# A change to a kernel

A Trainium2 kernel in Tile. Each change is traced through the code before it is run; then its result is given, and at the end why.

## The inputs

From the reference program:

~~~python
D_MODEL = 2048
BATCH = 1
SEQ = 512
DEPTH = 1
MEM_LEN = 256
HEAD_DIM = 64
A_WIDTH = 3 * D_MODEL // 8
A_HEADS = A_WIDTH // HEAD_DIM
A_PATTERNS = ((128, 1), (512, 4), (2048, 16))
B_WIDTH = D_MODEL // 4
B_HEADS = B_WIDTH // HEAD_DIM
BLOCK_Q = 128
C_HEADS = 4
C_VW = 3 * D_MODEL // 8
C_DV = C_VW // C_HEADS
C_DK = C_DV // 2
C_KW = C_HEADS * C_DK
C_GATE_RANK = 16
C_GATE_TAU = 16.0
C_CHUNK = 64
MIX_WIDTH = A_WIDTH + B_WIDTH + C_VW
PROJ_SPLITS = (A_WIDTH, A_WIDTH, A_WIDTH, B_WIDTH, B_WIDTH, B_WIDTH, B_HEADS, C_KW, C_KW, C_VW, C_VW, C_GATE_RANK)
PROJ_WIDTH = sum(PROJ_SPLITS)
CROSS_HEADS = 4
CROSS_DH = 128
CROSS_WIDTH = CROSS_HEADS * CROSS_DH
D_FF = ((8 * D_MODEL // 3 + 127) // 128) * 128
CONV_W = 3
REL_BUCKETS = 32
REL_MAX_DIST = 2048
EPS = 1e-6
kernel_name = 'hybrid_dilated_fox_gla_block'
_drawn_inputs = setup_inputs
def setup_inputs(seed: int = 0) -> dict:
    key = jax.random.key(seed)
    ks = jax.random.split(key, 21)
    def nrm(k, shape, scale):
        return jax.random.normal(k, shape, jnp.float32) * scale
    def gain(k, shape):
        return 1.0 + 0.05 * jax.random.normal(k, shape, jnp.float32)
    return {
        'x': nrm(ks[0], (BATCH, SEQ, D_MODEL), 1.0),
        'mem': nrm(ks[1], (BATCH, MEM_LEN, D_MODEL), 1.0),
        'rel_table': nrm(ks[2], (REL_BUCKETS, A_HEADS), 0.5),
        'mem_norm': gain(ks[3], (D_MODEL,)),
        'norm_final': gain(ks[4], (D_MODEL,)),
        'norm_mix': gain(ks[5], (DEPTH, D_MODEL)),
        'w_in': nrm(ks[6], (DEPTH, D_MODEL, PROJ_WIDTH), D_MODEL ** -0.5),
        'f_bias': 3.0 + nrm(ks[7], (DEPTH, B_HEADS), 0.1),
        'c_gate_w2': nrm(ks[8], (DEPTH, C_GATE_RANK, C_KW), C_GATE_RANK ** -0.5),
        'c_gate_b': nrm(ks[9], (DEPTH, C_KW), 0.1),
        'c_norm': gain(ks[10], (DEPTH, C_DV)),
        'w_out': nrm(ks[11], (DEPTH, MIX_WIDTH, D_MODEL), MIX_WIDTH ** -0.5),
        'norm_cross': gain(ks[12], (DEPTH, D_MODEL)),
        'w_cq': nrm(ks[13], (DEPTH, D_MODEL, CROSS_WIDTH), D_MODEL ** -0.5),
        'w_ckv': nrm(ks[14], (DEPTH, D_MODEL, 2 * CROSS_WIDTH), D_MODEL ** -0.5),
        'w_co': nrm(ks[15], (DEPTH, CROSS_WIDTH, D_MODEL), CROSS_WIDTH ** -0.5),
        'norm_ffn': gain(ks[16], (DEPTH, D_MODEL)),
        'w_up': nrm(ks[17], (DEPTH, D_MODEL, 2 * D_FF), D_MODEL ** -0.5),
        'conv_w': nrm(ks[18], (DEPTH, CONV_W, D_FF), CONV_W ** -0.5),
        'conv_b': nrm(ks[19], (DEPTH, D_FF), 0.02),
        'w_down': nrm(ks[20], (DEPTH, D_FF, D_MODEL), D_FF ** -0.5),
    }
def setup_inputs(seed=0):
    import zlib
    import numpy as np
    out = dict(_drawn_inputs(seed))
    spreads = {}
    factors = {'mem_norm': 7.73,
     'f_bias': 54.48,
     'c_gate_b': 3.45,
     'c_norm': 2.95,
     'norm_cross': 8.0,
     'conv_b': 36.901,
     'norm_ffn': 8.0}
    for name, (base, spread) in spreads.items():
        noise = np.random.default_rng([zlib.crc32(name.encode()), seed]).standard_normal(out[name].shape)
        drawn = base * np.exp(spread * noise) if base else spread * noise
        out[name] = __import__('jax').numpy.asarray(drawn.astype(out[name].dtype))
    for name, factor in factors.items():
        out[name] = (out[name] * factor).astype(out[name].dtype)
    return out
~~~

## The kernel

This version passes the check below. Parts that the changes do not touch are left out, as marked.

~~~python
import math
from collections import deque
from contextlib import ExitStack
import numpy as np
import concourse.bacc as bacc
import concourse.bass as bass
import concourse.tile as tile
from concourse import mybir
from concourse.bass_utils import run_bass_kernel_spmd
F32 = mybir.dt.float32
F32R = mybir.dt.float32r
I32 = mybir.dt.int32
AF = mybir.ActivationFunctionType
ALU = mybir.AluOpType
AX = mybir.AxisListType
P = 128
D = 2048
KT = D // P
S = 512
NT = S // P
MEM = 256
MT = MEM // P
EPS = 1e-6
DH = 64
A_HEADS = 12
B_HEADS = 8
A_PAIRS = A_HEADS // 2
B_PAIRS = B_HEADS // 2
C_HEADS = 4
C_DK = 96
C_DV = 192
RANK = 16
FOUR = 112
TAU = 16.0
X_HEADS = 4
X_DH = 128
D_FF = 5504
FT = D_FF // P
# ... lines 39 to 44 stand in the diff
GROUPS = 7
G_ORDER = (1, 2, 4, 5, 6, 3, 7)
ADDED = (5, 6, 4, 7)
SHIFT = 8
NV = KT // 4
UP_ORDER = (1, 5, 2, 6, 3, 4, 7)
LEVELS = (64, 32, 16, 8, 4, 2, 1)
A_PATTERNS = ((128, 1), (512, 4), (2048, 16))
REL_BUCKETS = 32
REL_MAX_DIST = 2048
NEG = -1e30
COL = (0, 512, 896, 1152)
PAR = 2
PTB = 4
WR = 5
WS = 5
QB = 1
W_G = 4
W_V = 1
W_R = 5
W_VA = 4
W_A = 4
W_VB = 3
W_B = 4
W_O = 6
W_X = 8
WARM = 8
M0 = 8
H0 = 4
H1 = 6
ST = 4
E0 = 14
E1 = 1
W0 = 6
W1 = 12
Q0 = 3
XL = 1
PB = 2
SB = 2
G0 = 3 * P + B_HEADS + RANK
GX = 640
O_QA, O_KA, O_VA = 0, 768, 1536
O_QB, O_KB, O_VB = 2304, 2816, 3328
O_F = 3840
O_QC, O_KC, O_VC, O_RC, O_GL = 3848, 4232, 4616, 5384, 6152
MIX_ORDER = list(range(10, 16)) + list(range(0, 10))
def _units_out(w, cols):
    k, n = w.shape[0] // P, len(cols) // P
    a = w[:, cols].reshape(k // 8, 8, P, n, P)
    return a.transpose(3, 0, 2, 1, 4).reshape(n * (k // 8), P, 8 * P)
def _units_pair(w, c0, c1):
    a = w.reshape(w.shape[0] // 256, 2, P, w.shape[1])
    parts = [a[:, i][:, :, c] for c, i in ((c0, 0), (c1, 0), (c1, 1), (c0, 1))]
    return np.stack([x.transpose(1, 0, 2).reshape(P, -1) for x in parts])
def _units_nat(w, cols):
    a = w[:, cols].reshape(KT // 2, 2, P, len(cols))
    return a.transpose(0, 2, 1, 3).reshape(KT // 2, P, 2 * len(cols))
def _units_quad(w):
    a = w.reshape(FP, 2, P, 8, 2, P)
    b = np.stack([a[:, i, :, :, j] for i, j in ((0, 0), (1, 0), (1, 1), (0, 1))], axis=2)
    both = b[:, :, :, :2].reshape(FP, P, 1024)
    ones = [b[p0:p1, :, :, 2:].transpose(3, 2, 1, 0, 4).reshape(6, 4, P, (p1 - p0) * P) for p0, p1 in FC]
    return both, ones
def _units_wide(w, k0, kn):
    a = w[k0 * P:(k0 + kn) * P].reshape(kn, P, 8, 2, P)
    return a.transpose(2, 1, 3, 0, 4).reshape(8, P, kn * 256)
def _t5_bucket(dist):
    max_exact = REL_BUCKETS // 2
    d = np.maximum(dist, 1).astype(np.float32)
    large = max_exact + (np.log(d / max_exact) / math.log(REL_MAX_DIST / max_exact)
                         * (REL_BUCKETS - max_exact)).astype(np.int32)
    return np.where(dist < max_exact, dist, np.minimum(large, REL_BUCKETS - 1)).astype(np.int32)
def _constants():
    f = np.float32
    d = 511 - np.arange(GX)
    count = np.zeros(GX, np.int64)
    for window, dil in A_PATTERNS:
        count += (d >= 0) & (d % dil == 0) & (d <= window)
    onehot = np.zeros((REL_BUCKETS, GX), f)
    ok = count > 0
# ... lines 125 to 132 left out
    for n, s in enumerate(LEVELS):
# ... lines 134 to 143 left out
def _pack(inp):
# ... lines 145 to 148 left out
    a["xT"] = f["x"][0].T.reshape(KT // 2, 2, P, S).transpose(0, 2, 1, 3)
    a["memT"] = f["mem"][0].T.reshape(KT // 4, 4, P, MEM).transpose(0, 2, 1, 3)
    vecs = [f["norm_mix"][0], f["norm_cross"][0], f["norm_ffn"][0], f["norm_final"], f["mem_norm"]]
    a["gains"] = np.concatenate([v.reshape(KT, P).T for v in vecs], axis=1)
# ... lines 153 to 167 left out
    w_out = f["w_out"][0].reshape(KT, P, D)[MIX_ORDER].reshape(D, D)
# ... lines 169 to 174 left out
    a["w_up"] = np.concatenate([_units_pair(w_up, slice(P * t, P * (t + 1)), slice(D_FF + P * t, D_FF + P * (t + 1)))
# ... lines 176 to 178 left out
    for c, o in enumerate(ones):
        a["w_d1%d" % c] = o
    a["w_dl"] = w_dn[2 * FP * P:].reshape(FK, P, 8, 256).transpose(2, 1, 0, 3).reshape(8, P, FK * 256)
# ... lines 182 to 193 left out
class _Trunk:
    def __init__(self, tc, es, d, out):
        self.tc, self.es, self.nc, self.d, self.out = tc, es, tc.nc, d, out
        nc = tc.nc
        self.con = es.enter_context(tc.tile_pool(name="con", bufs=1))
        self.wp = es.enter_context(tc.tile_pool(name="wp", bufs=1))
        self.mc = es.enter_context(tc.tile_pool(name="mc", bufs=1))
        self.ps = es.enter_context(tc.tile_pool(name="ps", bufs=1, space=bass.MemoryType.PSUM))
# ... lines 202 to 210 left out
        self.gains = con.tile([P, 5 * KT], F32, name="gains")
# ... lines 212 to 217 left out
        for _ in range(WARM):
            nc.tensor.matmul(warm[:, :P], self.ones, self.ones, start=True, stop=True)
        self.eps = con.tile([P, 1], F32, name="eps")
        nc.gpsimd.memset(self.eps, EPS)
# ... lines 222 to 232 left out
    def advance(self, n):
        while n >= 1 and self.bg:
            for g in list(self.bg)[:PAR]:
                if n < 1:
                    break
                try:
                    next(g)
# ... lines 240 to 251 left out
    def acc(self):
        return self.ps.tile([P, S], F32, name="acc", tag="acc", bufs=4)
    def pst(self, tag):
        return self.ps.tile([P, S], F32, name="ps" + tag, tag="att", bufs=4)
    def gain(self, i, k):
        return self.gains[:, i * KT + k:i * KT + k + 1]
    def xslot(self, n=S):
        hi = self.xp.tile([P, n], F32R, name="xhi", tag="xhi", bufs=KT, padded_shape=[P, S])
        lo = self.xp.tile([P, n], F32R, name="xlo", tag="xlo", bufs=KT, padded_shape=[P, S])
# ... lines 261 to 263 left out
        hi, lo = self.xslot(n)
        nc.scalar.activation(hi, src, AF.Copy)
        nc.vector.tensor_tensor(lo, src, hi.bitcast(F32), op=ALU.subtract)
        return hi, lo
    def split_to(self, hi, lo, src, g):
        self.nc.scalar.activation(hi, src, AF.Copy, scale=g)
        self.nc.vector.scalar_tensor_tensor(lo, src, g, hi.bitcast(F32), op0=ALU.mult, op1=ALU.subtract)
# ... lines 271 to 273 left out
        hi = self.wp.tile([P, n], F32R, name="whi", tag="whi", bufs=WS, padded_shape=[P, 512])
        lo = self.wp.tile([P, n], F32R, name="wlo", tag="wlo", bufs=WS, padded_shape=[P, 512])
        nc.scalar.activation(hi, r, AF.Copy)
        nc.vector.tensor_tensor(lo, r, hi.bitcast(F32), op=ALU.subtract)
# ... lines 278 to 280 left out
    def weights(self, src, pieces=1, keep=False, between=None):
        nc = self.nc
        n = src.shape[-1]
        raw = self.wp.tile([P, n], F32, name="wraw", tag="wraw", bufs=WR, padded_shape=[P, 1024])
        for i in range(pieces):
            c = slice(i * n // pieces, (i + 1) * n // pieces)
            nc.sync.dma_start(out=raw[:, c], in_=src[:, c])
# ... lines 288 to 290 left out
        for i in range(2):
            r = raw[:, i * n // 2:(i + 1) * n // 2]
# ... lines 293 to 299 left out
            parts.append((hi, lo))
# ... lines 301 to 304 left out
    def mm3(self, out, lh, ll, rh, rl, start, stop, mark=True, more=False):
        nc = self.nc
        nc.tensor.matmul(out, lh, rh, start=start, stop=False, skip_group_check=more)
        nc.tensor.matmul(out, lh, rl, start=False, stop=False, skip_group_check=more)
        last = nc.tensor.matmul(out, ll, rh, start=False, stop=stop, skip_group_check=more)
        if mark:
            self.last = last
    def out_units(self, src, nt, xs, evac, n=S):
        box = {}
        halves = len(xs) // 8
        def unit(half):
            if half == 0:
                box["ps"] = self.acc()
            w = self.weights(src[nt * halves + half])
            for kk in range(8):
                k = half * 8 + kk
                wh, wl = w(kk * P, P)
                self.mm3(box["ps"][:, :n], wh, wl, xs[k][0], xs[k][1], k == 0, k == len(xs) - 1)
# ... lines 323 to 327 left out
    def nat_units(self, src, u0, xs, tiles, evac, pieces=False, bank=None):
        box = {}
        def unit(u):
            if u == 0:
                box["ps"] = [(bank or self.acc)() for _ in range(tiles)]
# ... lines 333 to 335 left out
            for t in range(tiles):
                for kk in range(2):
                    k = 2 * u + kk
                    wh, wl = w(kk * n, n)
                    tt = slice(t * P, (t + 1) * P)
                    xh, xl = xs(k)
                    o = box["ps"][t][:, :n]
                    self.nc.tensor.matmul(o, xh[:, tt], wh, start=(k == 0), stop=False)
                    self.nc.tensor.matmul(o, xh[:, tt], wl, start=False, stop=False)
                    self.last = self.nc.tensor.matmul(o, xl[:, tt], wh, start=False, stop=(k == KT - 1))
                if t == 1:
                    self.tick()
                if u == KT // 2 - 1:
                    evac(t, box["ps"][t])
        return [lambda u=u: unit(u) for u in range(KT // 2)]
# ... lines 351 to 356 left out
    def stats(self, parts, n, name, pool=None):
        nc = self.nc
        tl = n // P
        ss = self.pst("T")
        for t in range(tl):
            for i, a in enumerate(parts):
                nc.tensor.matmul(ss[:, t:t + 1], a[:, t * P:(t + 1) * P], self.ones[:, 0:1],
                                 start=(i == 0), stop=(i == len(parts) - 1))
        rs = self.con.tile([P, tl], F32, name="rs" + name)
        nc.vector.tensor_scalar(rs, ss[:, :tl], 1.0 / D, EPS, op0=ALU.mult, op1=ALU.add)
# ... lines 367 to 377 left out
    def rms(self, parts, n, R, after=None, eps=EPS):
        ss = self.sums_of(parts, n)
        self.log_table(after or self.high)
        self.root(ss, n, R, *parts, eps=eps)
        return R
    def sums_of(self, parts, n):
        nc = self.nc
        ss = self.pst("T")[:, :n]
        for i, a in enumerate(parts):
# ... lines 387 to 390 left out
            with self.behind():
                nc.tensor.matmul(ss, self.onesr, hi, start=(i == 0), stop=False)
                nc.tensor.matmul(ss, self.onesr, lo, start=False, stop=(i == len(parts) - 1))
        return ss
# ... lines 395 to 397 left out
    def root(self, ss, n, R, r, u, eps=EPS):
        nc = self.nc
        nc.scalar.activation(r, ss, AF.Ln, scale=1.0 / D, bias=self.eps if eps else 0.0)
        nc.scalar.activation(r, r, AF.Exp, scale=-0.5)
        nc.vector.scalar_tensor_tensor(u, ss, D * eps, r, op0=ALU.add, op1=ALU.mult)
        nc.vector.scalar_tensor_tensor(u, u, -0.5 / D, r, op0=ALU.mult, op1=ALU.mult)
        nc.vector.scalar_tensor_tensor(R, u, 1.5, r, op0=ALU.add, op1=ALU.mult)
# ... lines 405 to 421 left out
    def attend(self, qf, kf, e, vv, bias_of, head, mix):
        nc, ab = self.nc, self.ab
        a = slice(DH * e, DH * e + DH)
        o = slice(DH - DH * e, 2 * DH - DH * e)
# ... lines 426 to 441 left out
        def scores(t):
            n = P * (t + 1)
            sc = self.pst("S")
            tt = slice(t * P, n)
# ... lines 446 to 501 left out
    def qk_units(self, src, p, group, xs):
# ... lines 503 to 506 left out
        def evac_k(ps):
# ... lines 508 to 511 left out
            for e in range(2):
                self.bg.append(self.attend(box["q"], box["k"], e, self.vv[group][p],
# ... lines 514 to 528 left out
    def gates(self):
        nc, gl = self.nc, self.pre
        d = self.d
        rows = [slice(o, o + RANK) for o in (0, 32, 64, 96)]
        w2 = gl.tile([FOUR, C_HEADS * C_DK], F32, name="w2")
# ... lines 534 to 537 left out
        fg4 = gl.tile([P, NT, FOUR], F32, name="fg4")
        nc.gpsimd.memset(fg4, 0.0)
        gb = gl.tile([C_DK, C_HEADS], F32, name="gb")
        with self.tc.issue_after(self.begun.ins):
            nc.gpsimd.dma_start(out=gb, in_=d["c_gb"])
        sm = gl.tile([C_DK, S], F32, name="smask")
# ... lines 544 to 548 left out
        w4 = gl.tile([FOUR, C_HEADS * C_DK], F32R, name="w4")
# ... lines 550 to 557 left out
        g4 = gl.tile([FOUR, S], F32R, name="g4")
# ... lines 559 to 562 left out
        for h in range(C_HEADS):
# ... lines 564 to 566 left out
            zs = gl.tile([C_DK, S], F32, name="zs", tag="zs", bufs=1)
# ... lines 568 to 572 left out
    def forget(self):
        nc, gl = self.nc, self.pre
# ... lines 575 to 580 left out
        z = gl.tile([B_HEADS, S], F32, name="fz", tag="zs", bufs=1)
        nc.vector.tensor_scalar(z, tp[:B_HEADS, :], fb, None, op0=ALU.add)
        n = self.neg_log_sigmoid(z, [B_HEADS, S])
        one = gl.tile([B_HEADS, S], F32, name="fone", tag="zs", bufs=1)
        nc.gpsimd.memset(one, 1.0)
        cn = gl.tile([B_HEADS, S], F32, name="cn")
# ... lines 587 to 600 left out
    def rel_bias(self):
        nc, gl = self.nc, self.pre
        two = [slice(0, REL_BUCKETS), slice(REL_BUCKETS, 2 * REL_BUCKETS)]
        oh = gl.tile([2 * REL_BUCKETS, GX], F32, name="oh")
        tb = gl.tile([2 * REL_BUCKETS, A_HEADS], F32, name="tb")
# ... lines 606 to 609 left out
        ohr = gl.tile([2 * REL_BUCKETS, GX], F32R, name="ohr")
        with self.tc.issue_after(self.turn.ins):
            nc.scalar.activation(ohr, oh, AF.Copy)
        tbr = gl.tile([2 * REL_BUCKETS, A_HEADS], F32R, name="tbr")
# ... lines 614 to 616 left out
        ln = gl.tile([A_HEADS, GX], F32, name="ln")
# ... lines 618 to 632 left out
    def gla(self):
        nc, gl = self.nc, self.core
        lm = gl.tile([P, len(LEVELS) * 64 + P], I32, name="lmask")
        nc.scalar.dma_start(out=lm, in_=self.d["c_lmask"])
        nrm = gl.tile([P, 6], F32, name="cnrm")
        nc.scalar.dma_start(out=nrm, in_=self.d["c_nrm"])
        on = [self.gv[:, c, :] for c in range(NT)]
        ss = gl.tile([P, NT, C_HEADS], F32, name="oss")
        def w(name, shape=(C_DK, S), bufs=1):
            return gl.tile(list(shape), F32, name=name, tag=name, bufs=bufs)
        ke = gl.tile([C_DK, S], F32, name="ke")
        nc.gpsimd.memset(ke, 0.0)
        for h in range(C_HEADS):
            q, k, b = self.gq[h], self.gk[h], self.gb[h]
            at = w("at", (P, NT, P), 1)
            nc.gpsimd.memset(at, 0.0)
            for li, s in enumerate(LEVELS):
# ... lines 650 to 681 left out
            for c in range(NT):
                cc = slice(c * P, (c + 1) * P)
# ... lines 684 to 703 left out
            hv = slice(h * C_DV, (h + 1) * C_DV)
            st = None
            for c in range(NT):
                cc = slice(c * P, (c + 1) * P)
# ... lines 708 to 724 left out
                nc.scalar.activation(jk, o[:, :C_DV], AF.Square, accum_out=ss[:, c, h:h + 1])
                yield
        ssf = ss.rearrange("p c h -> p (c h)")
        nc.vector.tensor_scalar(ssf, ssf, 1.0 / C_DV, EPS, op0=ALU.mult, op1=ALU.add)
        nc.gpsimd.tensor_tensor(ssf, ssf, self.mhalf, op=ALU.pow)
        for c in range(NT):
            for h in range(C_HEADS):
                hv = slice(h * C_DV, (h + 1) * C_DV)
                nc.vector.tensor_scalar(on[c][:, hv], on[c][:, hv], ss[:, c, h:h + 1], None, op0=ALU.mult)
# ... lines 734 to 745 left out
    def mixer(self):
# ... lines 747 to 753 left out
        gl = self.pool(es_gl, "gl", "right")
        self.pre = self.pool(es_pre, "pre", "right")
        self.fg = gl.tile([P, NT, B_HEADS + RANK], F32, name="fg")
        self.gq, self.gk, self.gb = [], [], []
        for h in range(C_HEADS):
            for g, n in ((self.gq, "gq"), (self.gk, "gk"), (self.gb, "gb")):
                g.append(gl.tile([C_DK, S], F32, name=n + str(h)))
        self.gv = gl.tile([P, NT, C_HEADS * C_DV], F32, name="gv")
        xs = {}
        parts = [self.pretile([P, S], i) for i in range(2)]
        def xtile(k):
            if k not in xs:
                raw = self.raw_tile(d["xT"], k, S, k == 0)
                xs[k] = self.split_gain(raw, self.gain(0, k))
                self.square(k, raw, parts, lambda n: self.pretile([P, n], 2 + k % 2))
                if k == KT - 1:
# ... lines 770 to 777 left out
        xl = [xs[k] for k in range(KT)]
        def evac_c(dst, scale, j):
            def f(ps):
                for rows, o, h in ((96, 0, j), (32, 96, 3)):
# ... lines 782 to 784 left out
                    if scale is None:
# ... lines 786 to 789 left out
        self.bg.append(self.gates())
        self.bg.append(self.forget())
        self.bg.append(self.rel_bias())
# ... lines 793 to 795 left out
        for j in range(6):
            units = self.out_units(d["w_qkc"], j, xl,
                                   evac_c(self.gq if j < 3 else self.gk, C_DK ** -0.5 if j < 3 else None, j % 3))
# ... lines 799 to 809 left out
        self.bg.append(self.gla())
# ... lines 811 to 832 left out
        self.x1 = [None] * KT
        sqs = self.sqs = [self.con.tile([P, S], F32, name="sq%d" % i, tag="sq%d" % i) for i in range(2)]
        def evac_o(dt):
            def f(ps):
                self.resid(dt, ps, None, sqs, lambda n: self.mp.tile([P, n], F32, name="sqt", tag="sqt", bufs=2))
            return f
        class Lazy:
            def __len__(s):
                return KT
            def __getitem__(s, k):
                return mtile(k)
        units = [self.out_units(d["w_o"], n, Lazy(), evac_o(n)) for n in range(KT)]
# ... lines 845 to 857 left out
        for n in range(4, KT):
            for u in units[n]:
                u()
                if n >= M0:
                    next(mem, None)
        for _ in mem:
            pass
    def memory(self):
# ... lines 866 to 868 left out
        for k in range(KT):
# ... lines 870 to 872 left out
            raw = four[:, k % 4, :]
            hi = mp.tile([P, MEM], F32R, name="mhi%d" % k)
            lo = mp.tile([P, MEM], F32R, name="mlo%d" % k)
            self.mem.append(self.split_to(hi, lo, raw, self.gain(4, k)))
            self.square(k, raw, parts, lambda n: mp.tile([P, n], F32, name="msqt", tag="msqt", bufs=2))
# ... lines 878 to 883 left out
    def resid(self, dt, ps, prev, sqs, tmp=None):
        nc = self.nc
        x1 = self.stream(dt) if prev is None else prev
        if prev is None:
# ... lines 888 to 891 left out
        if sqs is not None:
            self.square(dt, x1, sqs, tmp)
    def raw_tile(self, src, k, n, split=False):
        per = 1024 // n
        if k % per == 0:
            self.raw = self.wp.tile([P, per, n], F32, name="xraw", tag="wraw", bufs=WR, padded_shape=[P, 1024 // n, n])
            if split:
                for i in range(per):
                    self.nc.sync.dma_start(out=self.raw[:, i, :], in_=src[k // per, :, i, :])
            else:
                self.nc.sync.dma_start(out=self.raw, in_=src[k // per])
        return self.raw[:, k % per, :]
    def square(self, dt, x, sqs, tmp):
        nc = self.nc
        if dt < 2:
            nc.gpsimd.tensor_tensor(sqs[dt], x, x, op=ALU.mult)
        else:
# ... lines 909 to 912 left out
            added = eng.tensor_tensor(sqs[dt % 2], sqs[dt % 2], sq, op=ALU.add)
            if eng is nc.gpsimd:
# ... lines 915 to 917 left out
    def cross(self):
# ... lines 919 to 938 left out
        def more(n):
            for k in range(len(hs), min(len(hs) + n, KT)):
                hs.append(self.split_gain(self.x1[k], self.gain(1, k)))
        for i, u in enumerate(first):
            more((i >= H0) + (i >= H1))
            u()
            if i == ST:
                R = self.rms(self.sqs, S, self.con.tile([P, S], F32, name="R", tag="R"))
        more(KT)
# ... lines 948 to 952 left out
        def head(h, qf, t0, tn):
# ... lines 954 to 964 left out
            def scores(t):
                sc = self.pst("S")
                with self.behind():
                    self.mm3(sc[:, :MEM], qh[:, t * P:(t + 1) * P], ql[:, t * P:(t + 1) * P], kh[h], kl[h],
# ... lines 969 to 974 left out
            def turn(t):
# ... lines 976 to 979 left out
                tt = slice(t * P, (t + 1) * P)
# ... lines 981 to 993 left out
            hc = slice(h * X_DH, (h + 1) * X_DH)
            with self.behind():
                for b in range(MT):
                    self.mm3(po[:, :n], vh[b][:, hc], vl[b][:, hc], pth[:, b, :], ptl[:, b, :],
                             b == 0, b == MT - 1, False)
            tk = slice(t0 * P, (t0 + tn) * P)
# ... lines 1000 to 1004 left out
        def evac_q(h, t0, tn):
            tk = slice(t0 * P, (t0 + tn) * P)
            def f(ps):
                qf = cx.tile([P, tn * P], F32, name="cqf", tag="cqf", bufs=2, padded_shape=[P, S])
                nc.vector.scalar_tensor_tensor(qf, ps[:, :tn * P], X_DH ** -0.5, R[:, tk], op0=ALU.mult, op1=ALU.mult)
                self.bg.append(head(h, qf, t0, tn))
# ... lines 1011 to 1015 left out
        ws = [self.weights(d["w_cq"][2 * h + i]) for i in range(2)]
        self.rate = W_X / 2
        for t0 in (0, NT // 2):
            tk = slice(t0 * P, (t0 + NT // 2) * P)
            ps = self.acc()
            for k in range(KT):
                wh, wl = ws[k // 8](k % 8 * P, P)
                self.mm3(ps[:, :S // 2], wh, wl, hs[k][0][:, tk], hs[k][1][:, tk], k == 0, k == KT - 1)
# ... lines 1024 to 1027 left out
        sqs = self.sqs = [self.con.tile([P, S], F32, name="sq%d" % i, tag="sq%d" % i) for i in range(2)]
# ... lines 1029 to 1039 left out
        def put(pool, names):
            for i, s in enumerate(names):
# ... lines 1042 to 1044 left out
        def squares(k):
            for dt in (k, k + 1):
                if dt < 2:
                    nc.scalar.activation(sqs[dt], self.x1[dt], AF.Square)
                else:
                    sq = wx.tile([P, S], F32, name="xsqt", tag="xsqt", bufs=3)
                    nc.scalar.activation(sq, self.x1[dt], AF.Square)
                    nc.gpsimd.dma_start(out=sqs[dt % 2], in_=sq, accum_op=ALU.add)
        ws = [self.weights(d["w_co"][u]) for u in range(2)]
        for u in range(8):
            w = ws[u]
            pss = [self.acc(), self.acc()]
            for half in range(2):
                for k in range(4):
                    wh, wl = w((half * 4 + k) * P, P)
                    self.mm3(pss[half], wh, wl, oT[k][0], oT[k][1], k == 0, k == 3)
# ... lines 1061 to 1063 left out
            if u + 2 < 8:
                ws.append(self.weights(d["w_co"][u + 2]))
# ... lines 1066 to 1081 left out
        pa, pb = self.acc()[:, :HT], self.acc()[:, :HT]
        pc, pe = self.pst("C")[:, :HT], self.pst("E")[:, :HT]
        s1, s5 = [self.con.tile([P, HT], F32, name=n) for n in ("s1", "s5")]
# ... lines 1085 to 1102 left out
        self.inv = [s1, s5]
# ... lines 1104 to 1107 left out
        add = dict(accum_op=ALU.add, max_dma_last_dim=1024)
# ... lines 1109 to 1121 left out
    def down_sums(self):
        d = self.d
        self.two, self.one_sums = {}, {}
        for c, (p0, p1) in enumerate(FC):
# ... lines 1126 to 1154 left out
    def token_sums(self, v, tmp, place):
        nc = self.nc
        y = []
        for e in range(2):
# ... lines 1159 to 1162 left out
            y.append(t)
        a11, a21 = y[0][:, :, :HT], y[0][:, :, HT:]
        a12, a22 = y[1][:, :, :HT], y[1][:, :, HT:]
        sa, sb = [tmp.tile([P, 2, HT], F32, name=n, tag=n, bufs=1) for n in ("sa", "sb")]
# ... lines 1167 to 1169 left out
        def part(j):
            if j in made:
                nc.vector.tensor_tensor(src[j], made[j][0], made[j][1], op=made[j][2])
            th, tl = [place[j, v, n].rearrange("p (i c) -> p i c", c=HT) for n in range(2)]
# ... lines 1174 to 1187 left out
    def product(self, j, parts, ps, start, stop):
        for i in range(NP):
            th, tl = parts[i // 4]
            c = slice(i % 4 * P, (i % 4 + 1) * P)
            sh, sl = self.sums[j, i // 2]
            m = slice(i % 2 * HT, (i % 2 + 1) * HT)
            self.mm3(ps, th[:, c], tl[:, c], sh[:, m], sl[:, m], start and i == 0, stop and i == NP - 1, more=True)
    def up(self):
# ... lines 1196 to 1203 left out
        lo, hi = slice(0, HT), slice(HT, S)
# ... lines 1205 to 1207 left out
        def tt(out, a, b, op):
            nc.vector.tensor_tensor(out, a, b, op=op)
        def tmp(name, n=HT, bufs=1):
            return fb.tile([P, n], F32, name=name, tag=name, bufs=bufs)
        def one(f):
            u2, val, gp = tmp("u2"), tmp("val", S, 2), gps[f % 2]
            pd = self.pst("D")[:, :HT]
# ... lines 1215 to 1217 left out
            else:
# ... lines 1219 to 1222 left out
                if f == FT - 1:
                    old, b22 = [fb.tile([P, 1024], F32, name="b22", tag="b22", bufs=2) for _ in range(2)]
# ... lines 1225 to 1231 left out
                pa, pb, pc = self.acc()[:, :HT], self.acc()[:, :HT], self.pst("C")[:, :HT]
# ... lines 1233 to 1236 left out
                if f == 1:
                    self.root(self.ss, S, self.R, *self.sqs)
                    for v, t in zip(self.inv, (lo, hi)):
                        nc.vector.scalar_tensor_tensor(v, self.ss[:, t], D * EPS, self.R[:, t],
# ... lines 1241 to 1250 left out
                if pre and b22 is None:
# ... lines 1252 to 1254 left out
            tt(gp[:, 2:2 + HT], pc, u2, ALU.add)
            if f == 0:
                w4 = self.halves(t4)
                self.product(4, w4, pd, True, True)
                with self.tc.issue_after(self.third.ins):
                    self.ss = self.sums_of(self.sqs, S)
# ... lines 1261 to 1278 left out
            tt(gp[:, 2 + HT:], u3, s5, ALU.add)
# ... lines 1280 to 1283 left out
            if 2 <= f < KT + 2:
                x = self.x1[f - 2]
                for v, t in zip(self.inv, (lo, hi)):
                    nc.vector.scalar_tensor_tensor(x[:, t], x[:, t], 1.0 / D, v, op0=ALU.mult, op1=ALU.mult)
        def gate(f, gp, val):
# ... lines 1289 to 1293 left out
            self.silu = nc.scalar.activation(c, c, AF.Silu)
# ... lines 1295 to 1298 left out
            elif f % 2 == 0:
                self.even = c
                self.gd[f] = self.dr.tile([P, GROUPS * HT], F32, name="gd%d" % f)
                nc.sync.dma_start(out=self.gd[f][:, :HT], in_=c[:, lo])
            else:
                a, g = self.even, self.gd[f - 1]
                q0, q1 = self.sqs
                nc.sync.dma_start(out=g[:, HT:3 * HT], in_=c)
# ... lines 1307 to 1310 left out
                nc.sync.dma_start(out=g[:, 3 * HT:5 * HT], in_=q0)
                nc.sync.dma_start(out=g[:, 5 * HT:], in_=q1)
# ... lines 1313 to 1319 left out
    def gated(self, k, tiles):
        parts = []
        for t in tiles:
            c, n = len(parts), min(t.shape[-1] // HT, GROUPS - len(parts))
            with self.tc.issue_after(self.turn.ins):
                self.turn = self.nc.gpsimd.dma_start(out=t[:, :n * HT], in_=self.gd[2 * k][:, c * HT:(c + n) * HT])
            parts += [t[:, i * HT:(i + 1) * HT] for i in range(n)]
        return parts
    def ffn(self):
# ... lines 1329 to 1331 left out
        lo, hi = slice(0, HT), slice(HT, S)
        def tt(out, a, b, op):
            nc.vector.tensor_tensor(out, a, b, op=op)
# ... lines 1335 to 1341 left out
        def columns(raw, cuts):
            blocks, c0 = [], 0
            for c in cuts:
                th, tl = self.split_weights(raw[:, c0:c0 + c])
                blocks += [(th[:, i:i + P], tl[:, i:i + P]) for i in range(0, c, P)]
                c0 += c
            return blocks
        cells = self.cells
        rows = [cells[GROUPS * r:GROUPS * (r + 1)] for r in range(GROUPS)]
        def cell(c, k, j):
            i = UP_ORDER.index(j)
            t = rows[i][k] if c % 2 else rows[k][i]
            return t[:, lo], t[:, hi]
        def load(c, k, parts):
            for j, src in zip(G_ORDER, parts):
                h, l = cell(c, k, j)
                nc.scalar.activation(h, src, AF.Copy)
                nc.vector.tensor_tensor(l, src, h.bitcast(F32), op=ALU.subtract)
        stage, wide, own = [], [], []
        def open_fp():
            self.es_fb.close()
            self.es_fa.close()
            fp = self.pool(es, "fp", "left")
            stage.append(self.sqs + [fp.tile([P, 768], F32, name="graw")])
            stage.extend([fp.tile([P, n], F32, name="graw%d%d" % (i, n)) for n in (1024, 768)] for i in range(2))
            rows[-1].append(fp.tile([P, S + SHIFT], F32R, name="cell")[:, SHIFT:])
            wide.extend(fp.tile([P, S], F32, name="wide%d" % i) for i in range(6))
            stage.append(wide[:4])
            own.append(fp)
            own.extend(fp.tile([P, HT], F32, name=n) for n in ("s1", "s5"))
        todo, tail = deque(), deque()
        def chunk(c):
            p0, p1 = FC[c]
            n = p1 - p0
            def mm(out, w, k, j, start, stop):
                self.mm3(out, w[0], w[1], *cell(c, k, j), start, stop, more=True)
            ps = {}
            for i, j in enumerate(G_ORDER):
                ps[j] = self.pst("Q") if i < 3 or i == 6 else self.acc()
            for k in range(n):
                if c == 0 and k < len(self.early):
                    load(c, k, self.early[k])
                else:
                    if not own:
                        self.last_gate()
                        open_fp()
                    parts = self.gated(p0 + k, stage[(k if c else k - len(self.early)) % len(stage)])
                    if c:
                        with tc.issue_after(self.mark.ins):
                            load(c, k, parts)
                    else:
                        load(c, k, parts)
                plain = columns(raw_tile(d["w_d2"][p0 + k][:, :768], 768), (512, 256))
                sums = columns(raw_tile(self.two[p0 + k], 1024), (512, 512))
                for js, blocks in (((1, 2, 3), plain), (ADDED, sums)):
                    for i, j in enumerate(js):
                        for q in range(2):
                            mm(ps[j][:, q * HT:(q + 1) * HT], blocks[2 * i + q], k, j, k == 0 and q == 0,
                               k == n - 1 and q == 1)
            fp, s1, s5 = own
            t1, t5, u, w = wide[:4]
            def into(tile, tok, t, op):
                for q in range(2):
                    x = self.x1[2 * q + tile][:, tok]
                    tt(x, x, t[:, q * HT:(q + 1) * HT], op)
            nc.scalar.activation(t1, ps[1], AF.Copy)
            nc.scalar.activation(t5, ps[5], AF.Copy)
            todo.extend([
                lambda: tt(w, ps[2], t1, ALU.add),
                lambda: tt(u, t1, ps[6], ALU.subtract),
                lambda: tt(t1, ps[3], u, ALU.add),
                lambda: into(0, lo, w, ALU.add),
                lambda: tt(u, u, ps[7], ALU.subtract),
                lambda: tt(w, ps[4], u, ALU.add),
                lambda: tt(t1, t1, t5, ALU.add),
                lambda: into(1, lo, t1, ALU.subtract),
                lambda: into(0, hi, w, ALU.add),
                lambda: tt(u, u, t5, ALU.add),
                lambda: into(1, hi, u, ALU.subtract)])
            cuts = (384, 384) if n == 6 else (512, 384)
            def product(raw, j, out, start, stop, end=False):
                blocks = columns(raw, cuts)
                for k in range(n):
                    mm(out, blocks[k], k, j, start and k == 0, stop and k == n - 1)
# ... lines 1426 to 1432 stand in the diff
                tail_of(to, raw)
            for q in range(6):
                pa, pb, pc, pd = [b[:, :HT] for b in (self.acc(), self.acc(), self.pst("C"), self.pst("D"))]
                u2 = fp.tile([P, HT], F32, name="u2", tag="u2")
                val, gp = wide[4:6]
                src = d["w_d1%d" % c][q]
                pre = self.one_sums.get((c, q))
                end = c == len(FC) - 1 and q == 5
                def made(i, *terms):
                    if pre:
                        return raw_tile(pre[i], n * P)
                    tt(terms[0], terms[0], terms[1], ALU.add)
                    return terms[0]
                b11 = raw_tile(src[0], n * P)
                b12 = None if pre else raw_tile(src[3], n * P)
                b22 = None if pre else raw_tile(src[2], n * P, fp)
                b21 = None if pre else raw_tile(src[1], n * P)
                product(b11, 1, pa, True, True)
                self.mark = nc.scalar.activation(s1, pa, AF.Copy)
                product(made(0, b11, b12), 5, pc, True, True, end)
                nc.scalar.activation(s5, pc, AF.Copy)
                product(raw_tile(src[1], n * P) if pre else b21, 2, pa, False, True, end)
                nc.scalar.activation(val[:, lo], pa, AF.Copy)
                product(made(1, b11, b22), 6, pb, True, True, end)
                tt(u2, s1, pb, ALU.subtract)
                product(raw_tile(src[2], n * P, fp) if pre else b22, 3, pc, False, True, end)
                tt(gp[:, lo], pc, u2, ALU.add)
                b12 = made(3, b12, b22)
                b11 = made(2, b11, b21)
                if end:
                    for u in range(len(ws), 8):
                        tail_of(ws, raw_tile(d["w_dl"][u], FK * 256))
                product(b11, 4, pd, True, True, end)
                product(b12, 7, pb, False, True, end)
                u3 = fp.tile([P, HT], F32, name="u2", tag="u2")
                tt(u3, s1, pb, ALU.subtract)
                tt(val[:, hi], u3, pd, ALU.add)
                tt(gp[:, hi], u3, s5, ALU.add)
                for i, (t, op) in enumerate(((val, ALU.add), (gp, ALU.subtract))):
                    x = self.x1[4 + 2 * q + i]
                    tt(x, x, t, op)
# ... lines 1474 to 1511 stand in the diff
                sq = self.wp.tile([P, tw], F32, name="fsqx", tag="whi", bufs=WS, padded_shape=[P, 512])
                nc.scalar.activation(sq, x, AF.Square)
                sqs[1].append(sq)
# ... lines 1515 to 1528 stand in the diff
                if dt == 1:
                    nc.vector.scalar_tensor_tensor(Rs, u, 1.5, r, op0=ALU.add, op1=ALU.mult)
                if on_pool(hf, dt):
                    nc.gpsimd.tensor_tensor(x, x, Rs, op=ALU.mult)
                else:
                    nc.vector.scalar_tensor_tensor(x, x, self.gain(3, dt), R, op0=ALU.mult, op1=ALU.mult)
                eng = nc.sync if dt % 2 or not hf else nc.gpsimd if on_pool(hf, dt) else nc.scalar
                eng.dma_start(out=self.out[dt * P:(dt + 1) * P, tok], in_=x)
                if dt % 2:
                    yield
        spreads = {}
        w0 = write(0)
        for dt in range(KT):
# ... lines 1542 to 1548 stand in the diff
            added = finish(1, dt)
            if dt == E0 + E1:
# ... lines 1551 to 1567 stand in the diff
        self.es_sx.close()
def build(tc, d, out):
    with ExitStack() as es:
        t = _Trunk(tc, es, d, out)
        t.mixer()
        t.cross()
        t.ffn()
def kernel(**inputs):
    arrays = _pack(inputs)
    nc = bacc.Bacc("TRN2", target_bir_lowering=False, num_devices=1, dynamic_dma_scratch_size=2048)
    d = {}
    feed = {}
    for name, a in arrays.items():
        feed["in_" + name] = a
        d[name] = nc.dram_tensor("in_" + name, a.shape, mybir.dt.from_np(a.dtype), kind="ExternalInput").ap()
    out = nc.dram_tensor("out_0_dram", (D, S), F32, kind="ExternalOutput").ap()
    with tile.TileContext(nc) as tc:
        build(tc, d, out)
    r = run_bass_kernel_spmd(nc, [feed], core_ids=[0])
    return np.ascontiguousarray(r.results[0]["out_0_dram"].T).reshape(1, S, D)
~~~

## The check

Each version is built for the chip and then run in the instruction-level simulator with its race detector on. The run must end, and the outputs must be finite and agree with the reference within bounds. A version can fail by a data race, a semaphore race, a deadlock, NaN or inf, wrong values, a read of memory that it has not written, or a refusal by the build. The simulator fills memory that was never written with NaN and refuses most reads of bytes that still belong to an earlier tile. Tile gives a tile its slot at its first write; tiles of one tag take their slots in the order in which the code first writes them, while other ready work may be reordered; a deadlock over slots is found when the kernel is built.

## Change 1, to the kernel above

~~~diff
--- before.py
+++ after.py
@@ -39,6 +39,7 @@
 HT = S // 2
 NP = KT // 2
 FK = 3
+TOKENS = (slice(0, 320), slice(320, S))
 FP = (FT - FK) // 2
 FC = ((0, 6), (6, 13), (13, 20))
 SUMMED = ((0, 5), (5,), (5,))
@@ -1426,7 +1427,7 @@
                 if todo and (q == 0 or j in UP_ORDER[::2]):
                     todo.popleft()()
                 if end:
-                    for _ in range(4):
+                    for _ in range(min(4, len(tail))):
                         tail.popleft()()
             for to, raw, src in later if c == len(FC) - 1 else ():
                 nc.gpsimd.dma_start(out=raw, in_=src)
@@ -1474,38 +1475,46 @@
         free = (rows[r][i] for i in range(GROUPS) for r in range(GROUPS))
         gk, ws = [], []
         def tail_part(to, raw):
-            t = next(free)
-            nc.scalar.activation(t[:, lo], raw, AF.Copy)
-            tt(t[:, hi], raw, t[:, lo].bitcast(F32), ALU.subtract)
-            to.append((t[:, lo], t[:, hi]))
+            if to is gk:
+                h, l = next(free), next(free)
+            else:
+                t = next(free)
+                h, l = t[:, lo], t[:, hi]
+                to = to[-1]
+            nc.scalar.activation(h, raw, AF.Copy)
+            tt(l, raw, h.bitcast(F32), ALU.subtract)
+            to.append((h, l))
         def tail_of(to, raw):
+            if to is gk:
+                tail.append(lambda: tail_part(to, raw))
+                return
             to.append([])
             for i in range(raw.shape[-1] // HT):
-                tail.append(lambda i=i, r=to[-1]: tail_part(r, raw[:, i * HT:(i + 1) * HT]))
+                tail.append(lambda i=i, r=[to[-1]]: tail_part(r, raw[:, i * HT:(i + 1) * HT]))
         for c in range(len(FC)):
             if c == len(FC) - 1:
                 (q0, q1, g), (a0, a1), (b0, b1) = stage[:3]
                 later = [(gk, t[:, :S], self.gd[2 * FP + i]) for i, t in enumerate((q0, q1, g))]
                 later += [(ws, t[:, :FK * 256], d["w_dl"][i]) for i, t in enumerate((a0, a1, b0, b1))]
             chunk(c)
-        tw = HT
-        toks = [lo, hi]
-        sqs, turns, copies = [], [], []
-        for t, to in zip(wide, (sqs, sqs, turns, copies)):
-            to.append([t[:, lo], t[:, hi]])
-        turns, copies = turns[0], copies[0]
+        widths = [t.stop - t.start for t in TOKENS]
+        sqs = [[wide[i][:, t] for i in range(2)] for t in TOKENS]
+        turns = [wide[i][:, TOKENS[0]] for i in (2, 3)]
+        copies = [wide[4][:, t] for t in TOKENS]
         def turn(n):
             turns.reverse()
-            return turns[0]
+            return turns[0][:, :n]
         for v in self.inv:
             nc.vector.scalar_tensor_tensor(v, v, EPS / (P * D), v, op0=ALU.mult, op1=ALU.mult)
         def finish(hf, dt):
-            tok = toks[hf]
+            tok, tw = TOKENS[hf], widths[hf]
             ps = self.pst("D")[:, :tw]
             c = slice(dt % 2 * P, (dt % 2 + 1) * P)
             for k in range(FK):
-                (wh, wl), (gh, gl) = ws[dt // 2][k], gk[k][hf]
-                self.mm3(ps, wh[:, c], wl[:, c], gh, gl, k == 0, k == FK - 1)
+                (wh, wl), (gh, gl) = ws[dt // 2][k], gk[k]
+                if hf and dt == KT - 1 and k == FK - 1:
+                    add(2)
+                self.mm3(ps, wh[:, c], wl[:, c], gh[:, tok], gl[:, tok], k == 0, k == FK - 1)
             x = self.x1[dt][:, tok]
             added = nc.vector.tensor_tensor(x, ps, x, op=ALU.add)
             if hf and dt >= E0:
@@ -1515,14 +1524,18 @@
             else:
                 self.square(dt, x, sqs[hf], turn)
                 if dt == 0:
-                    tt(sqs[hf][0], sqs[hf][0], self.inv[hf], ALU.add)
+                    for i, v in enumerate(self.inv):
+                        a, b = max(tok.start, i * HT), min(tok.stop, (i + 1) * HT)
+                        if a < b:
+                            t = sqs[hf][0][:, a - tok.start:b - tok.start]
+                            tt(t, t, v[:, a - i * HT:b - i * HT], ALU.add)
             if on_pool(hf, dt):
                 nc.scalar.activation(x, x, AF.Copy, scale=self.gain(3, dt))
             return added
         def on_pool(hf, dt):
             return dt % 3 == 2 and dt < 12 + 4 * (1 - hf)
         def write(hf):
-            tok = toks[hf]
+            tok = TOKENS[hf]
             R, (r, u), Rs = spreads[hf], sqs[hf][:2], copies[hf]
             for dt in range(KT):
                 x = self.x1[dt][:, tok]
@@ -1542,7 +1555,7 @@
             finish(0, dt)
             if tail:
                 tail.popleft()()
-        ss = self.acc()[:, :tw]
+        ss = self.acc()[:, :widths[1]]
         def add(i):
             nc.tensor.matmul(ss, self.ones, sqs[1][i], start=(i == 0), stop=(i == KT - E0 + 1))
         for dt in range(KT):
@@ -1551,17 +1564,16 @@
                 add(0)
                 add(1)
             if dt == Q0:
-                spreads[0] = self.rms(sqs[0], tw, self.acc()[:, :tw], self.silu, 0)
+                spreads[0] = self.rms(sqs[0], widths[0], self.acc()[:, :widths[0]], self.silu, 0)
             if W0 <= dt < W1:
                 with tc.issue_after(added.ins):
                     next(w0, None)
-        for i in range(2, KT - E0 + 2):
-            add(i)
+        add(KT - E0 + 1)
         with tc.issue_after(added.ins):
             for _ in w0:
                 pass
-        spreads[1] = self.acc()[:, :tw]
-        self.root(ss, tw, spreads[1], *sqs[1][:2], eps=0)
+        spreads[1] = self.acc()[:, :widths[1]]
+        self.root(ss, widths[1], spreads[1], *sqs[1][:2], eps=0)
         for _ in write(1):
             pass
         es.close()
~~~

### Trace

1. Hunks in order.
- H1 adds `TOKENS = (slice(0, 320), slice(320, S))`.
- H2 changes the pop count after an `end` product to `min(4, len(tail))`.
- H3 lets a `gk` part take two whole cells, and wraps the `ws` target in a one-element list.
- H3 also replaces `tw`, `toks` and the half tiles by `widths` and slices of `wide[0..4]`; `copies` moves to `wide[4]`.
- H3 has `finish` slice `gh[:, tok]`, and calls `add(2)` inside the last `finish`.
- H4 splits the addition of `self.inv` over the halves, and `write` takes `TOKENS[hf]`.
- H5 and H6 size `ss`, `spreads` and `root` by `widths`, and replace the closing loop over `add` by `add(KT - E0 + 1)`.

2. H2 and the queue. `later` gives 3 `gk` parts and 4 `ws` tiles of 768/256 = 3 parts each, so 15. In q = 5 the products 5, 2, 6 and 3 have `end`. They pop 4, 4, 4 and 3; the fourth would have emptied the deque without the `min`. Then `range(len(ws), 8)` is 4 to 7, adding 12. Products 4 and 7 pop 8. Four remain: `ws[6][2]` and `ws[7][0..2]`. The loop of `finish(0, dt)` pops one after each trip, so they are gone after dt = 3. `ws[6]` is first read at dt = 12. All three `gk` entries come in the first pop. No empty list is indexed.

3. H3 closures. Could `to is gk` misroute? For `gk` the lambda holds the parameters `to` and `raw` of its own call, so each keeps its own. For `ws` the default `r=[to[-1]]` is a new list, never `gk`, and `to = to[-1]` gives the inner list for that tile. The tuples land as `ws[u][k]`, as `finish` reads them.

4. Cells. Are they free when written? `free` walks column i = 0 over 7 rows, then i = 1. Chunk 2 is even, so `cell` gives `rows[k][i]` with `i = UP_ORDER.index(j)`: column 0 is j = 1, column 1 is j = 5, column 2 is j = 2. After product 5 the first pop uses 2+2+2+1 = 7 cells, column 0 only, whose product 1 has been issued. Later totals are 11 against 21, 15 against 28, 18 against 35, then 22 and 26. The sum is 6 + 24 = 30 of 49. Each cell is F32R and S wide, and a `gk` raw is `t[:, :S]`, so shapes agree. Tile orders the write behind the product's read.

5. Token slices. hf = 0 reads `gh[:, 0:320]`, hf = 1 reads `gh[:, 320:512]`. `ps` is 320 or 192 columns, below the 512 fp32 of a bank. The offset 320 × 4 = 1280 bytes is a multiple of 4. The raw is in token order, since the old parts were `lo` then `hi` by `hf`.

6. Scratch. `sqs[0]` is columns 0:320 of `wide[0]` and `wide[1]`; `sqs[1]` is 320:512 of the same tiles, so they are disjoint. `turns` is 320 columns of `wide[2]` and `wide[3]`; `turn(n)` cuts to `n`. What `square` passes as `n` stands in left-out lines. `copies` uses `wide[4]`, which was `val`; its last reader, `tt(x, x, t, op)`, precedes and Tile tracks it. The 11 `todo` entries that touch `wide[:4]` are gone by q = 1: seven pops in q = 0 and four at j in (1, 2, 3, 7).

7. H4 sums. hf = 0: i = 0 covers 0..256 with `v[:, 0:256]`; i = 1 covers a = 256, b = 320 with `t` at 256:320 and `v[:, 0:64]`. hf = 1: i = 0 gives a = 320, b = 256 and is skipped; i = 1 gives `t` at 0:192 and `v[:, 64:256]`. Each token gets its own term once, after `square(0)` has written `sqs[hf][0]`.

8. H3 and H6, the order of `add`. With `KT - E0 + 1` = 3 the sum needs i = 0, 1, 2, 3, and `start=(i == 0)`. `E0` = 14 and `E1` = 1. Where are 0 and 1 issued? The loop reads `added = finish(1, dt)`, then `if dt == E0 + E1:` with `add(0)` and `add(1)`. That is dt = 15, after `finish(1, 15)` returns. Where is 2 issued? Inside that same `finish(1, 15)`, at k = 2, by `if hf and dt == KT - 1 and k == FK - 1`. Its operand exists, since `sqs[1][2]` was appended at dt = 14. The issued order is therefore 2, 0, 1, 3. Earlier trips, such as dt = 0 and dt = 14, issue none.

9. Following it. `add(2)` is the first write of `ss` and has `start=False`. `ss` takes its `acc` slot there, from a tag of 4 banks that every earlier `acc` tile used, among them `pa` and `pb` with columns 0:256 written by matmuls. The Trainium skill's PSUM page says a matmul without `first_mm` adds where the bit is set, and that the bits stay set until a `first_mm` matmul there. Columns 0:192 have their bits set, so the matmul takes in bytes of the earlier tile. Nothing opens the group for `ss` before it, and `add` passes no `skip_group_check`.

10. If the run continued, `add(0)` with `start=True` would clear the bits and overwrite columns 0:192, losing the squares of block 14. `add(1)` and `add(3)` add the rest. Tokens 320..511 would then have 15 of 16 blocks in their mean square, so R would be about 3 percent too large: finite and wrong. Could Tile restore the order? `add(2)` and `add(0)` write the same bytes, and that dependency keeps code order.

11. The remaining places. `spreads[0]` has 320 columns and `rms` gets the same width. `root(ss, widths[1], ...)` uses `sqs[1][:2]`, 192 wide. `acc` demand after the chunk is `spreads[0]`, `ss` and `spreads[1]`, within 4. `add(3)` follows the append at dt = 15. No further fault shows.

12. Weighing. The one fault is the order 2, 0, 1, 3 on `ss`, certain on every schedule. Its first consequence is the accumulation by `add(2)` onto an unopened bank that still holds an earlier tile's sums; the lost block comes after it. The forecast is a failure at that accumulating read, with wrong values as the result if the simulator lets it pass.

Verdict before the run: it reads memory that it has not written, or goes out of bounds (chance of passing: 3 in 100).

### Result

The version read memory that it had not written, or went out of bounds.

~~~text
RuntimeError: Attempt to read data for psum tensor acc_27458 (id: 681) accessed memory that's potentially conflicting with
  - acc_26718 (line 254, 
~~~

## Trying a fix

Steps 8 and 9 found this. `acc_27458` is `ss`, read by the accumulation of `add(2)`; `acc_26718` is an earlier `acc` tile whose sums remain there, and the message is cut after it. `add(0)` must open the group before `finish(1, 15)`; `dt == E0` suffices.

~~~diff
--- before.py
+++ after.py
@@ -1561,5 +1561,5 @@
         for dt in range(KT):
             added = finish(1, dt)
-            if dt == E0 + E1:
+            if dt == E0:
                 add(0)
                 add(1)
~~~

After `finish(1, 14)` both `sqs[1][0]` and `sqs[1][1]` hold their last square, since blocks from `E0` are appended instead. The order becomes 0, 1, 2, 3, with one `start=True` first and the stop last. `ss` stays open beside the `ps` of block 15, in another bank. The `acc` demand stays within 4. What remains is a fault the first hid, chiefly in the 320 and 192 column slices or the hidden lines of `square`. Chance of passing: 88 in 100.

The patched version passed the check.

The run confirms that opening the group on `ss` at `dt == E0` cures the fault, with `add(2)` kept in the last `finish`; the patched version was not run on a chip. "`add(0)` must open the group before `finish(1, 15)`" is too strict: before `add(2)` inside that call is enough. The patch gives up the one-trip delay `E1`, so `add(0)` and `add(1)` come before block 15's products in the code's order, and no printed line but its definition names `E1` now.

## Why change 1 failed

The Trainium skill's PSUM page gives the deciding rule: without `first_mm` a matmul adds where the bit is set, and `first_mm` clears the bank's bits and overwrites. Before the change the closing loop issued `add(2)` and `add(3)` after the trip that issued `add(0)` and `add(1)`, and this protected the order. On a chip `add(0)` would discard the squares of block 14, so tokens 320 to 511 would be scaled wrongly (not run).

The trace in hindsight. Step 8 decided it with the issue order, and step 9 followed it to the earlier tile's bytes. One phrase in step 2 misleads: "the fourth would have emptied the deque without the `min`". The fourth pop group finds 15 - 12 = 3 entries and empties the deque with the `min`; without it a fourth `popleft` would raise. The other counts recompute: 30 of 49 cells, 7 + 4 = 11 pops of `todo`, and a factor of sqrt(16/15), about 1.033, for step 10. Step 6 left the use of `n` inside `square` to left-out lines. The patched version keeps the cells, slices and widths of the change and passes.

To carry over. When a matmul of a PSUM accumulation is moved, list the issue order of the whole group over all trips and check that the one with `start=True` still comes first.
